# A change to a kernel

A Trainium2 kernel in Tile. Each change is traced through the code before it is run; then its result is given, and at the end why.

## The inputs

From the reference program:

~~~python
D_MODEL = 1024
BATCH = 1
SEQ = 512
DEPTH = 1
MIX_WIDTH = 512
FOX_HEAD_DIM = 64
FOX_HEADS = MIX_WIDTH // FOX_HEAD_DIM
FOX_BLOCK = 128
HGRN_KEY_DIM = 64
HGRN_HEADS = MIX_WIDTH // HGRN_KEY_DIM
HGRN_VAL_DIM = MIX_WIDTH // HGRN_HEADS
HGRN_CHUNK = 64
RWKV_HEAD_DIM = 64
RWKV_HEADS = MIX_WIDTH // RWKV_HEAD_DIM
RWKV_DECAY_RANK = 64
RWKV_ICLR_RANK = 64
RWKV_VRES_RANK = 32
RWKV_GATE_RANK = 128
RWKV_LN_EPS = 64e-5
N_BRANCH = 3
D_FF = 2816
CONV_WIDTH = 3
NORM_EPS = 1e-6
MASK_VALUE = -1e30
LOG_FLOOR = 1e-30
FOX_SIZES = (MIX_WIDTH, MIX_WIDTH, MIX_WIDTH, FOX_HEADS)
HGRN_SIZES = (MIX_WIDTH, MIX_WIDTH, MIX_WIDTH, MIX_WIDTH)
RWKV_SIZES = (MIX_WIDTH, MIX_WIDTH, MIX_WIDTH, RWKV_DECAY_RANK, RWKV_ICLR_RANK, RWKV_GATE_RANK)
GATE_SIZES = (D_MODEL, D_MODEL, D_MODEL)
GROUP_SIZES = (sum(FOX_SIZES), sum(HGRN_SIZES), sum(RWKV_SIZES), sum(GATE_SIZES))
N_IN = sum(GROUP_SIZES)
kernel_name = 'hybrid_fox_hgrn2_rwkv7_block'
_first_inputs = setup_inputs
~~~

The reference program's inputs, by name, type and shape:

~~~text
x: float32 [1, 512, 1024]
c: float32 [1, 1024]
w_ada: float32 [1, 1024, 6144]
b_ada: float32 [1, 6144]
norm1_g: float32 [1, 1024]
norm2_g: float32 [1, 1024]
w_in: float32 [1, 1024, 8456]
fox_b_f: float32 [1, 8]
fox_q_gain: float32 [1, 64]
fox_k_gain: float32 [1, 64]
hgrn_lb: float32 [1, 512]
hgrn_o_gain: float32 [1, 64]
rwkv_mu: float32 [1, 1792]
rwkv_w0: float32 [1, 512]
rwkv_w2: float32 [1, 64, 512]
rwkv_a0: float32 [1, 512]
rwkv_a2: float32 [1, 64, 512]
rwkv_g2: float32 [1, 128, 512]
rwkv_k_k: float32 [1, 512]
rwkv_k_a: float32 [1, 512]
rwkv_r_k: float32 [1, 8, 64]
rwkv_ln_w: float32 [1, 512]
rwkv_ln_b: float32 [1, 512]
rwkv_vres_down: float32 [0, 1024, 32]
rwkv_vres_mu: float32 [0, 32]
rwkv_v0: float32 [0, 512]
rwkv_v2: float32 [0, 32, 512]
w_branch: float32 [1, 3, 512, 1024]
w_out: float32 [1, 1024, 1024]
w_up: float32 [1, 1024, 5632]
conv_w: float32 [1, 3, 5632]
conv_b: float32 [1, 5632]
w_down: float32 [1, 2816, 1024]
~~~

## The kernel

This version passes the check below. Parts that the changes do not touch are left out, as marked.

~~~python
import math
from contextlib import ExitStack
import concourse.bass as bass
import concourse.tile as tile
from concourse import mybir
from concourse._compat import with_exitstack
F32 = mybir.dt.float32
F32R = mybir.dt.float32r
I32 = mybir.dt.int32
AF = mybir.ActivationFunctionType
ALU = mybir.AluOpType
AX = mybir.AxisListType
PSUM = bass.MemoryType.PSUM
DRAM = bass.MemoryType.DRAM
D, S, W, DFF = 1024, 512, 512, 2816
FOX0, HG0, RW0, GA0 = 0, 1544, 3592, 5384
EXPM = math.exp(-0.5)
CONST_COLS = [("ident", 128), ("gmask0", 128), ("gmask1", 128), ("bones", 128),
              ("hind32", 32), ("half16", 2), ("nhalf32", 2), ("id64", 64), ("sel8", 8), ("i16", 256), ("causal", 512)]
CONST_OFF, _o = {}, 0
for _n, _w in CONST_COLS:
    CONST_OFF[_n] = (_o, _o + _w)
    _o += _w
NCONST = _o
LEVELS = (1, 2, 4, 8, 16, 32)
ROWS = [("b_ada", 48), ("norm1_g", 8), ("norm2_g", 8), ("rwkv_mu", 14), ("rwkv_w0", 4), ("rwkv_a0", 4),
# ... lines 27 to 32 left out
NROWS = _o
NFIRST = 56
@with_exitstack
def block_kernel(ctx: ExitStack, tc: tile.TileContext, I, out, dbg=None, upto=99):
    nc = tc.nc
    sync, v, s, g, pe = nc.sync, nc.vector, nc.scalar, nc.gpsimd, nc.tensor
    P = 128
    cp = ctx.enter_context(tc.tile_pool(name="c", bufs=1))
    hp = ctx.enter_context(tc.tile_pool(name="h", bufs=1))
    wp = ctx.enter_context(tc.tile_pool(name="w", bufs=3))
    bp = ctx.enter_context(tc.tile_pool(name="b", bufs=1))
    uvp = ctx.enter_context(tc.tile_pool(name="uv", bufs=2))
    dp = ctx.enter_context(tc.tile_pool(name="d", bufs=1, space=DRAM))
    psm = ctx.enter_context(tc.tile_pool(name="psm", bufs=3, space=PSUM))
    psb = ctx.enter_context(tc.tile_pool(name="psb", bufs=5, space=PSUM))
    NP2 = 62
    WB = (3, 6, 6)
    NF = 3
    NRW = 10
    AI, TI, NT = 1, 2, 4
    FIRST = [RW0 + 12 * P, RW0 + 4 * P, RW0, RW0 + 8 * P]
    LO_POOL = 4
    LAT = (0.9, 1.65)
    MORDER = (1, 0, 2)
    cnt = [0]
    def nm(n):
        cnt[0] += 1
        return f"{n}_{cnt[0]}"
    def T2(n, shape=(P, 512), dt=F32):
        return bp.tile(list(shape), dt, tag="p2", bufs=NP2, name=nm(n))
    def small(n, shape, bufs=2):
        return bp.tile(list(shape), F32, tag="sm_" + n, bufs=bufs, name=nm(n))
    clk = [0.0]
    def mm(o, lhsT, rhs, start=True, stop=True):
        n = rhs.free_size() if hasattr(rhs, "free_size") else math.prod(rhs.shape[1:])
        if rhs.dtype == F32R:
            clk[0] += n / 2400
        else:
            half = (0.5 if lhsT.shape[0] <= 64 else 1.0) * (0.25 if math.prod(lhsT.shape[1:]) <= 32 else 1.0)
            clk[0] += half * max(0.17, n / 600)
        return pe.matmul(o, lhsT=lhsT, rhs=rhs, start=start, stop=stop)
    def transpose(o, i, idn):
        clk[0] += 0.11 if i.shape[0] > 64 else 0.07
        pe.transpose(o, i, idn)
    avail = {}
    def need(*keys):
        for k in keys:
            while k not in avail:
                yield None
        t = max(avail[k][0] for k in keys) - clk[0]
        if t > 0:
            yield t
        return [avail[k][1] for k in keys]
    def post(key, val, lat=0.0):
        avail[key] = (clk[0] + lat, val)
    def run(streams):
        live = [[gen, 0.0, False] for gen in streams]
        while live:
            done = False
            for st in live:
                if st[1] > clk[0] + 1e-9:
                    continue
                c0, n0 = clk[0], len(avail)
                try:
                    lat = next(st[0])
                except StopIteration:
                    live.remove(st)
                    done = True
                    break
                if lat is None and c0 == clk[0] and n0 == len(avail):
                    continue
                lat = lat or 0.0
                st[1] = clk[0] + (lat * LAT[0] + LAT[1] if lat else 0.0)
                done = True
                break
            if not done:
                later = [st[1] for st in live if st[1] > clk[0] + 1e-9]
                assert later, "streams wait for each other"
                clk[0] = min(later)
    def PSM():
        return psm.tile([P, 512], F32, tag="mm", name=nm("mm"))
    def PSB():
        return psb.tile([P, 512], F32, tag="br", name=nm("br"))
    def dump(name, ap_sb, ap_dram):
        if dbg is not None and name in dbg:
            sync.dma_start(ap_dram(dbg[name]), ap_sb)
    def bc(ap, axis, shape):
        return ap.unsqueeze(axis).broadcast_to(list(shape))
    def as3(t, b):
        return t.rearrange("p (a b) -> p a b", b=b)
    con = cp.tile([P, NCONST], F32, name="con")
    lmask = cp.tile([P, 5, 32], I32, name="lmask")
    last = {}
    def behind(key, emit):
        if key in last:
            with tc.issue_after(last[key]):
                r = emit()
        else:
            r = emit()
        last[key] = r.ins
        return r
    def first_dma(o, i):
        behind("dma", lambda: sync.dma_start(o, i))
    crow = cp.tile([8, P], F32, name="crow")
    first_dma(crow, I["c"].rearrange("l (a b) -> (l a) b", b=P))
    first_dma(con[:, 0:P], I["consts"][:, 0:P])
    def K(n):
        a, b = CONST_OFF[n]
        return con[:, a:b]
    ident = K("ident")
    neghalf = cp.tile([P, 64], F32, name="neghalf")
    g.memset(neghalf, -0.5)
    ones = cp.tile([P, P], F32, name="ones")
    g.memset(ones, 1.0)
    cols = cp.tile([P, NROWS], F32, name="cols")
    def C(n, j=0, k=1):
        o = ROW_OFF[n] + j
        return cols[:, o:o + k]
# ... lines 151 to 169 left out
    def put_rows(rows, first):
        a, b = (0, NFIRST) if first else (NFIRST, NROWS)
        ps = PSB()
        pe.transpose(ps[:, 0:b - a], rows[0:b - a, :], ident[0:b - a, 0:b - a])
        v.tensor_copy(cols[:, a:b], ps[:, 0:b - a])
    modc = cp.tile([P, 48], F32, name="modc")
    def ada_load(j, start=False):
        raws = []
        for k in range(8):
            raw = T2("ada")
            (first_dma if start else sync.dma_start)(raw, I["w_ada"][0, k * P:(k + 1) * P, j * 512:(j + 1) * 512])
            raws.append(raw)
        return raws
# ... lines 183 to 210 left out
    cb = cp.tile([P, 8, 32], F32, name="cb")
    v.tensor_copy(cb, bc(cs, 2, [P, 8, 32]))
    sel = cp.tile([P, 1], F32, name="sel")
    v.tensor_reduce(out=sel, in_=ident.rearrange("p (a b) -> p a b", b=32)[:, :, 0], axis=AX.X, op=ALU.add)
    def ada_put(j, ps):
        v.tensor_tensor(out=modc[:, 4 * j:4 * j + 4], in0=ps[:, 0:4], in1=C("b_ada", 4 * j, 4), op=ALU.add)
    def ada_first(j):
        ps = PSB()
        for k in range(8):
            q = k % 4
            mm(ps[32 * q:32 * q + 32, :], cb[:, k, :], ada_raw[j][k], k < 4, k >= 4)
        part = T2("adap")
        s.activation(part, ps, AF.Copy)
        ps = PSB()
        for q in range(4):
            last["ada"] = mm(ps[:, q:q + 1], part[:, q * P:(q + 1) * P], sel).ins
        ada_put(j, ps)
    def rstd_of(ss, n, eps, dst, w):
        g.tensor_scalar(out=dst, in0=ss, scalar1=1.0 / n, scalar2=eps, op0=ALU.mult, op1=ALU.add)
        last["rstd"] = g.tensor_tensor(out=dst, in0=dst, in1=neghalf[:, :w], op=ALU.pow).ins
    hhi = hp.tile([P, 8, 512], F32R, tag="hhi", name="hhi")
    hlo = hp.tile([P, 8, 512], F32R, tag="hlo", name="hlo")
    def norm_stats(xs):
        ss = small("ss", [P, 2], 4)
        for hf in range(2):
            junk = T2("junk")
            last["sq"] = s.activation(junk, xs[hf], AF.Square, accum_out=ss[:, hf:hf + 1]).ins
        v.tensor_tensor(out=ss[:, 0:1], in0=ss[:, 0:1], in1=ss[:, 1:2], op=ALU.add)
        r = small("r", [P, 1], 4)
        rstd_of(ss[:, 0:1], D, 1e-6, r, 1)
        return r
    def norm_scale(xs, r):
        pair = []
        for hf in range(2):
            t = T2("xn")
            last["xn"] = v.tensor_scalar_mul(t, xs[hf], r).ins
            pair.append(t)
        return pair
    def normed(xs):
        return norm_scale(xs, norm_stats(xs))
    def modulation(sc, gname, sc_j, ks):
        v.scalar_tensor_tensor(out=sc[:, ks], in0=modc[:, sc_j + ks.start:sc_j + ks.stop], scalar=1.0,
                               in1=C(gname, ks.start, ks.stop - ks.start), op0=ALU.add, op1=ALU.mult)
    def turned(xn, tts, k):
        ps = PSB()
        for i, tt in enumerate(tts):
            pe.transpose(ps[:, i * P:(i + 1) * P], xn[tt][k // 4][:, (k % 4) * P:(k % 4 + 1) * P], ident)
        return ps
    def modulated(ps, tts, k, sc, sh_j, hi, lo):
        n = len(tts) * P
        tsl = slice(tts[0] * P, tts[0] * P + n)
        hf32 = T2("hf")
        last["mod"] = s.activation(hf32[:, :n], ps[:, :n], AF.Identity, bias=modc[:, sh_j + k:sh_j + k + 1], scale=sc[:, k:k + 1]).ins
        last["hi"] = v.tensor_copy(hi[:, k, tsl], hf32[:, :n]).ins
        v.tensor_tensor(out=lo[:, k, tsl], in0=hf32[:, :n], in1=hi[:, k, tsl].bitcast(F32), op=ALU.subtract)
    nld = [0]
    def split(raw, shape, leng):
        hi = wp.tile(list(shape), F32R, tag="whi", bufs=WB[1], name=nm("whi"))
        lo = wp.tile(list(shape), F32R, tag="wlo", bufs=WB[2], name=nm("wlo"))
        with tc.issue_after(last["hi"]), tc.issue_after(last["mod"]):
            s.activation(hi, raw, AF.Copy)
            (g if leng == "g" else v).tensor_tensor(out=lo, in0=raw, in1=hi.bitcast(F32), op=ALU.subtract)
        return hi, lo
    def load(src, r0, nr, c0, ncol):
        nld[0] += 1
        sh = [P, nr // P, ncol]
        raw = wp.tile(sh, F32, tag="raw", bufs=WB[0], name=nm("raw"))
        sync.dma_start(raw, src[r0:r0 + nr, c0:c0 + ncol].rearrange("(k p) n -> p k n", p=P))
        return split(raw, sh, "g" if nld[0] % LO_POOL == 0 else "v")
    def load4(src, c0, hf):
        hi, lo = load(src, hf * 512, 512, c0, P)
        return [(hi[:, k, :], lo[:, k, :]) for k in range(4)]
    def load8(src, c0):
        return load4(src, c0, 0) + load4(src, c0, 1)
    def mm3(ps, lh, ll, rh, rl, first, last):
        mm(ps, lh, rh, first, False)
        mm(ps, lh, rl, False, False)
        mm(ps, ll, rh, False, last)
    ALLT = list(range(4))
# ... lines 290 to 302 left out
    def fsplit(i):
        hi, lo = T2("fwh", [P, 4, P], F32R), T2("fwl", [P, 4, P], F32R)
        s.activation(hi, fraw[i], AF.Copy)
        v.tensor_tensor(out=lo, in0=fraw[i], in1=hi.bitcast(F32), op=ALU.subtract)
        return [(hi[:, k, :], lo[:, k, :]) for k in range(4)]
    def fmm(i, k):
        mm3(fps[i], fw[i][k][0], fw[i][k][1], hhi[:, k, :], hlo[:, k, :], k == 0, k == 7)
# ... lines 310 to 336 left out
    HS = [slice(0, 64), slice(64, 128)]
    Q = [slice(32 * q, 32 * q + 32) for q in range(4)]
    def chunk_tokens(src, dst):
        ps = PSB()
        for tt in range(4):
            transpose(ps[:, tt * P:(tt + 1) * P], src[:, tt * P:(tt + 1) * P], ident)
        for par in range(2):
            pv = ps[HS[par]].rearrange("p (c e b) -> p c e b", e=2, b=64)
            for hh in range(2):
                for d in dst:
                    s.activation(d(hh, par), pv[:, :, hh, :], AF.Copy)
    def chunk_channels(src):
        ps = PSB()
        for i in range(4):
            transpose(ps[:, i * P:(i + 1) * P], src[:, 2 * i:2 * i + 2, :].rearrange("p a b -> p (a b)"), ident)
        pv = ps.rearrange("p (i e t) -> p i e t", e=2, t=64)
        return [(hh, par, pv[HS[par], :, hh, :]) for hh in range(2) for par in range(2)]
    def by_par(t, hh, par):
        return t[HS[hh]].rearrange("p (i two t) -> p i two t", two=2, t=64)[:, :, par, :]
    def head_rstd(pss, n, eps, dst):
        v.tensor_scalar(out=dst, in0=pss, scalar1=1.0 / n, scalar2=eps, op0=ALU.mult, op1=ALU.add)
        g.tensor_tensor(out=dst, in0=dst, in1=neghalf[:, :dst.shape[-1]], op=ALU.pow)
    def head_spread(rn):
        rnx = T2("rnx")
        v.tensor_copy(as3(rnx, 64), bc(rn, 2, [P, 8, 64]))
        return rnx
    def head_bcast(rnx):
        psr = PSB()
        for tt in range(4):
            transpose(psr[:, tt * P:(tt + 1) * P], rnx[:, tt * P:(tt + 1) * P], ident)
        return psr
# ... lines 368 to 380 left out
    def split2(t):
        hi, lo = T2("shi", dt=F32R), T2("slo", dt=F32R)
        s.activation(hi, t, AF.Copy)
        v.tensor_tensor(out=lo, in0=t, in1=hi.bitcast(F32), op=ALU.subtract)
        return hi, lo
# ... lines 386 to 396 left out
    def hgrn(gi):
        sig, q = yield from need(("hf", gi), ("hq", gi))
        gate = T2("gate")
        v.tensor_scalar(out=gate, in0=sig, scalar1=omlb[:, gi:gi + 1], scalar2=lb[:, gi:gi + 1],
# ... lines 401 to 407 left out
        yield 3.5
        psd = yield from head_sums([pr])
        dg = small("dg", [P, 8])
        for hh in range(2):
# ... lines 412 to 419 left out
        for li, m in enumerate(LEVELS):
# ... lines 421 to 446 left out
            yield 2.0
        vi, = yield from need(("hi", gi))
        VM = [T2("VM", [P, 8, 64]) for _ in range(2)]
        kt = T2("ktok", [P, 8, 64])
# ... lines 451 to 457 left out
        AQ = [a, T2("AQ", [P, 8, 64])]
# ... lines 459 to 487 left out
        on = T2("on", [P, 8, 64])
        v.tensor_tensor(out=on, in0=as3(ps, 64), in1=bc(ss, 2, [P, 8, 64]), op=ALU.mult)
        yield 1.0
        og, = yield from need(("hg", gi))
        y = T2("yh")
        for hh, par, pv in chunk_channels(on):
# ... lines 494 to 512 left out
    ncum = dp.tile([6, 8, 512], F32, name="ncum")
# ... lines 514 to 518 left out
    def fox_decay():
        ps = PSB()
        for ip, part in enumerate((hhi, hlo)):
            for k in range(8):
                q = k % 4
                mm(ps[32 * q:32 * q + 32, :], wf[:, k, :], part[:, k, :].bitcast(F32), ip == 0 and k < 4,
                   ip == 1 and k >= 4)
        fp = T2("fp")
        s.activation(fp, ps, AF.Copy)
        yield 6.0
        ps = PSB()
        mm(ps[0:8, :], K("sel8"), fp)
        z = T2("z", [8, 512])
        v.tensor_scalar(out=z, in0=ps[0:8, :], scalar1=C("fox_b_f")[0:8, :], scalar2=0.0, op0=ALU.add, op1=ALU.add)
        nz = T2("nz", [8, 512])
        v.scalar_tensor_tensor(out=nz, in0=z, scalar=-1.0, in1=z, op0=ALU.mult, op1=ALU.min)
        yield 1.5
        s.activation(nz, nz, AF.Exp)
        s.activation(nz, nz, AF.Ln, bias=1.0)
        yield 2.0
        v.scalar_tensor_tensor(out=z, in0=z, scalar=0.0, in1=nz, op0=ALU.min, op1=ALU.subtract)
        one = T2("one", [8, 512])
        g.memset(one, 1.0)
        cum = T2("ncum", [8, 512])
        v.tensor_tensor_scan(out=cum, data0=one, data1=z, initial=0.0, op0=ALU.mult, op1=ALU.add)
        for i in range(3):
            part, neg = T2("cpart", [8, 512], F32R), T2("cneg", [8, 512], F32R)
            v.tensor_copy(part, cum)
            v.tensor_scalar(out=neg, in0=part.bitcast(F32), scalar1=-1.0, scalar2=0.0, op0=ALU.mult, op1=ALU.add)
            if i < 2:
                v.tensor_tensor(out=cum, in0=cum, in1=part.bitcast(F32), op=ALU.subtract)
            sync.dma_start(ncum[i], part.bitcast(F32))
            sync.dma_start(ncum[3 + i], neg.bitcast(F32))
        yield 0.0
    def fox_evac(n, gi, ps):
        raw = T2(n)
        s.activation(raw, ps, AF.Copy)
        post((n, gi), raw, 1.0)
    def fox(gi):
        rn = small("qkr", [P, 2, 4, 2])
        raws = yield from need(("fq", gi), ("fk", gi))
        sqs = [T2("qsq") for _ in range(2)]
        for qi in range(2):
            s.activation(sqs[qi], raws[qi], AF.Square)
        yield 1.2
        pss = yield from head_sums(sqs)
        v.tensor_scalar(out=rn, in0=pss[:, :, :, 0:2], scalar1=1.0 / 64, scalar2=1e-6, op0=ALU.mult, op1=ALU.add)
        rn = rn.rearrange("p i q e -> p i (q e)")
        g.tensor_tensor(out=rn, in0=rn, in1=as3(neghalf[:, 0:16], 8), op=ALU.pow)
        A = [[T2("qk1", dt=F32R) for _ in range(2)] for _ in range(2)]
        B = [[T2("qk2", [70, 512], F32R) for _ in range(2)] for _ in range(2)]
# ... lines 570 to 575 left out
        for qi in range(2):
# ... lines 577 to 592 left out
            yield 0.0
        vc, = yield from need(("fv", gi))
        ps = PSB()
        for tt in range(4):
            transpose(ps[:, tt * P:(tt + 1) * P], vc[:, tt * P:(tt + 1) * P], ident)
        V = T2("fv")
# ... lines 599 to 601 left out
        for tt in range(4):
            n = (tt + 1) * P
            PTs, Ls = [], []
            for hh in range(2):
# ... lines 606 to 609 left out
                L = T2("L")
# ... lines 611 to 628 left out
            for hh in range(2):
# ... lines 630 to 632 left out
                PT = T2("PT")
# ... lines 634 to 651 left out
        raw, hi, lo = T2("w2", [64, 512]), T2("w2h", dt=F32R), T2("w2l", [64, 512], F32R)
# ... lines 653 to 659 left out
    bones = cp.tile([P, P], F32R, name="bonesr")
    onesr = cp.tile([P, P], F32R, name="onesr")
    g2s = []
    def prep():
        yield 10.0
        with tc.issue_after(last["hi"]):
            v.tensor_copy(bones, K("bones"))
            v.tensor_copy(onesr, ones)
        yield 30.0
        g2s.extend(split2(g2))
        yield 0.0
    ones64 = cp.tile([P, 64], F32, name="ones64")
# ... lines 672 to 701 left out
    def f2(ap):
        return ap.rearrange("p a b -> p (a b)")
    def dview(t, off, dims):
        flat = t if len(t.shape) == 1 else t.rearrange("a b -> (a b)")
        base = flat[0:1]
        return bass.AP(base.tensor, base.offset + off, dims)
    def rwkv_a(gi):
        gs = slice(gi * P, (gi + 1) * P)
        if gi > 1:
            yield from need(("chained", gi - 2))
        L1, kx = yield from need(("rwa", 0), ("rk", gi))
        def lowrank(ps, i):
            mm(ps, w2s[i][0][:, gs], L1[i], True, False)
            mm(ps, w2s[i][1][:, gs], L1[i][0:64, :], False, True)
# ... lines 716 to 726 left out
        rn = small("rn", [P, 8])
        pss = yield from head_sums([sq])
        v.tensor_scalar_max(rn.rearrange("p (q e) -> p q e", e=2), pss[:, 0, :, 0:2], 1e-24)
        g.tensor_tensor(out=rn, in0=rn, in1=neghalf[:, 0:8], op=ALU.pow)
# ... lines 731 to 750 left out
        yield 2.5
        rx, vx = yield from need(("rr", gi), ("rv", gi))
        wc = small("wc", [P, 8], 2)
        g.tensor_copy(wc, as3(cum, 64)[:, :, 63])
        AR, BK = [], []
# ... lines 756 to 770 left out
        G, BT = [[None, None], [None, None]], []
# ... lines 772 to 782 left out
        d1 = dp.tile([8 * 8320], F32, tag="d1", bufs=2, name=nm("d1"))
# ... lines 784 to 788 left out
        XZ = T2("XZ", [64, 2, 16, 16])
        X = XZ[:, 0, :, :]
# ... lines 791 to 798 left out
        UV = uvp.tile([P, 8, 2, 64], F32, tag="UV", bufs=2, name=nm("UV"))
        chunk_tokens(vx, [lambda hh, par: UV[HS[1 - hh], par::2, hh, :]])
        yield 1.5
        R = [T2("R", [P, 4, 2, 64]) for _ in range(2)]
# ... lines 803 to 821 left out
            yield 0.5
        g.tensor_copy(XZ[:, 1, :, :], X.rearrange("p i j -> p j i"))
        d2 = dp.tile([2, 8 * 2048], F32, tag="d2", bufs=2, name=nm("d2"))
        Xc = T2("Xc", [P, 2, 8, 16])
        for x in range(2):
            sync.dma_start(d2[x].rearrange("(s e) -> s e", e=256), XZ[:, x].rearrange("p i j -> p (i j)"))
            sync.dma_start(Xc[:, x], dview(d2, x * 8 * 2048, [[16, 128], [2048, 8], [1, 16]]))
        yield 5.0
        XZ16 = T2("XZ16", [P, 2, 8, 32])
        v.tensor_tensor(out=XZ16.rearrange("p x c (b j) -> p (x c) b j", b=2),
                        in0=Xc.rearrange("p x c j -> p (x c) j").unsqueeze(2).broadcast_to([P, 16, 2, 16]),
                        in1=K("half16").unsqueeze(1).unsqueeze(3).broadcast_to([P, 16, 2, 16]), op=ALU.mult)
        yield 0.7
        ps = PSB()
        for c in range(8):
            for q in range(4):
                mm(ps[Q[q], c * 32:c * 32 + 32], G[q // 2][c // 4][Q[q], c % 4, 32 * (q % 2):32 * (q % 2) + 32], XZ16[Q[q], 0, c, :])
        Y16 = T2("Y16", [P, 8, 32])
        s.activation(Y16, ps[:, 0:256].rearrange("p (c j) -> p c j", j=32), AF.Copy)
        yield 0.6
        ps = PSB()
        for c in range(8):
            for q in (0, 2):
                mm(ps[Q[q], c * 32:c * 32 + 32], XZ16[Q[q], 1, c, :], Y16[Q[q], c, :])
            for q in range(4):
                mm(ps[Q[q], 256 + c * 32:256 + c * 32 + 32], Y16[Q[q], c, :], XZ16[Q[q], 1, c, :])
        XZ32 = T2("XZ32", [P, 2, 8, 32])
        psv = ps.rearrange("p (x c j) -> p x c j", x=2, j=32)
        v.tensor_tensor(out=XZ32[:, 1], in0=XZ16[:, 1], in1=psv[:, 1], op=ALU.subtract)
        for q in (0, 2):
            v.tensor_tensor(out=XZ32[Q[q], 0], in0=XZ16[Q[q], 0], in1=psv[Q[q], 0], op=ALU.subtract)
        yield 0.8
        Z64 = T2("Z64", [P, 8, 64])
        v.tensor_tensor(out=Z64.rearrange("p c (b j) -> p c b j", b=2), in0=bc(XZ32[:, 1], 2, [P, 8, 2, 32]),
                        in1=K("nhalf32").unsqueeze(1).unsqueeze(3).broadcast_to([P, 8, 2, 32]), op=ALU.mult)
        ps = PSB()
        for c in range(8):
            for hh in range(2):
                mm(ps[Q[2 * hh + 1], c * 32:c * 32 + 32], G[hh][c // 4][Q[2 * hh], c % 4, 32:64], XZ32[Q[2 * hh], 0, c, :])
        Y32 = T2("Y32", [P, 8, 32])
        for hh in range(2):
            s.activation(Y32[Q[2 * hh + 1]], ps[Q[2 * hh + 1], 0:256].rearrange("p (c j) -> p c j", j=32), AF.Copy)
        yield 0.8
        ps = PSB()
        for c in range(8):
            for hh in range(2):
                mm(ps[Q[2 * hh], c * 32:c * 32 + 32], Y32[Q[2 * hh + 1], c, :], XZ32[Q[2 * hh + 1], 1, c, :])
        for hh in range(2):
            s.activation(Z64[Q[2 * hh], :, 32:64], ps[Q[2 * hh], 0:256].rearrange("p (c j) -> p c j", j=32), AF.Copy)
        for hf in range(2):
            ps = PSB()
            for cl in range(4):
                transpose(ps[:, cl * P:(cl + 1) * P], f2(BK[hf][:, cl]), ident)
            for hh in range(2):
                s.activation(G[hh][hf][:, :, 0:64], ps.rearrange("p (c e k) -> p c e k", e=2, k=64)[:, :, hh, :], AF.Copy)
        yield 1.0
        W = T2("W", [P, 8, 64])
        for hf in range(2):
            ps = PSB()
            for cl in range(4):
                for hh in range(2):
                    mm(ps[HS[hh], cl * P:(cl + 1) * P], Z64[HS[hh], hf * 4 + cl, :], f2(R[hf][HS[hh], cl]))
            pv = ps.rearrange("p (c x k) -> p c x k", x=2, k=64)
            v.tensor_copy(W[:, hf * 4:hf * 4 + 4, :], pv[:, :, 0, :])
            for hh in range(2):
                s.activation(UV[HS[hh], hf * 4:hf * 4 + 4, hh, :], pv[HS[hh], :, 1, :], AF.Copy)
        post(("A", gi), (G, AR, UV, W, wc, bv), 1.2)
        yield 0.0
    def rwkv_b(gi):
        gs = slice(gi * P, (gi + 1) * P)
        (G, AR, UV, W, wc, bv), = yield from need(("A", gi))
        MT = T2("MT", [P, 8, 64])
        for hf in range(2):
            ps = PSB()
            for cl in range(4):
                for hh in range(2):
                    hs = HS[hh]
                    mm(ps[hs, cl * P:(cl + 1) * P], W[hs, hf * 4 + cl, :], G[hh][hf][hs, cl, :])
            pv = ps.rearrange("p (c x k) -> p c x k", x=2, k=64)
            v.tensor_tensor(out=MT[:, hf * 4:hf * 4 + 4, :], in0=pv[:, :, 0, :], in1=bc(K("id64"), 1, [P, 4, 64]), op=ALU.add)
            v.tensor_tensor(out=AR[hf][:, :, 1, :], in0=pv[:, :, 1, :], in1=AR[hf][:, :, 1, :], op=ALU.add)
        ST = T2("ST", [P, 8, 64])
        ps = PSB()
        for c in range(7):
            for hh in range(2):
                mm(ps[HS[hh], c * 64:(c + 1) * 64], G[hh][c // 4][:, c % 4, 0:64], UV[:, c, hh, :])
        v.tensor_tensor(out=ST[:, 1:, :], in0=as3(ps, 64)[:, 0:7, :], in1=bc(wc[:, 0:7], 2, [P, 7, 64]), op=ALU.mult)
        yield 1.2
        for c in range(1, 7):
            ps = PSB()
            for hh in range(2):
                mm(ps[HS[hh], 0:64], MT[HS[hh], c, :], ST[HS[hh], c, :])
            v.scalar_tensor_tensor(out=ST[:, c + 1, :], in0=ps[:, 0:64], scalar=wc[:, c:c + 1], in1=ST[:, c + 1, :],
                                   op0=ALU.mult, op1=ALU.add)
            yield 0.4
        pso = PSB()
        for hh in range(2):
            hs = HS[hh]
            for c in range(1, 8):
                mm(pso[hs, c * 64:(c + 1) * 64], AR[c // 4][hs, c % 4, 1, :], ST[hs, c, :], c == 1, False)
        for hh in range(2):
            for c in range(8):
                mm(pso[HS[hh], c * 64:(c + 1) * 64], G[hh][c // 4][:, c % 4, 64:128], UV[:, c, hh, :], False, c == 7)
        ot = T2("ot", [P, 8, 64])
        s.activation(ot, as3(pso, 64), AF.Copy)
        yield 0.8
        post(("chained", gi), None)
        sm = small("gsum", [P, 8])
        v.tensor_reduce(out=sm, in_=ot, axis=AX.X, op=ALU.add, negate=True)
        v.tensor_scalar(out=sm, in0=sm, scalar1=1.0 / 64, scalar2=0.0, op0=ALU.mult, op1=ALU.add)
        xc = T2("gxc", [P, 8, 64])
        v.tensor_tensor(out=xc, in0=ot, in1=bc(sm, 2, [P, 8, 64]), op=ALU.add)
        yield 2.0
        sq = T2("gsq", [P, 8, 64])
        s.activation(sq, xc, AF.Square)
        yield 0.7
        vr = small("gvar", [P, 8])
        v.tensor_reduce(out=vr, in_=sq, axis=AX.X, op=ALU.add)
        head_rstd(vr, 64, 64e-5, vr)
        yield 1.5
        v.tensor_tensor(out=xc, in0=xc, in1=bc(vr, 2, [P, 8, 64]), op=ALU.mult)
        yield 0.7
        sgl, = yield from need(("rg", 0))
        y = T2("yr")
        for hh, par, pv in chunk_channels(xc):
            s.activation(by_par(y, hh, par), pv, AF.Identity, scale=C("rwkv_ln_w", gi)[HS[hh]], bias=C("rwkv_ln_b", gi)[HS[hh]])
        psg = PSB()
        mm3(psg, g2s[0][:, gs], g2s[1][:, gs], sgl[0], sgl[1], True, True)
        yield 1.2
        v.tensor_tensor(out=y, in0=y, in1=bv, op=ALU.add)
        v.tensor_tensor(out=y, in0=y, in1=psg, op=ALU.mult)
        yield 1.2
        dump("yr", y, lambda d: d[gi * P:(gi + 1) * P, :])
        post(("y", 2, gi), y, 0.0)
    gt1 = [T2("gt1") for _ in range(2)]
    gt2 = [T2("gt2") for _ in range(2)]
    mg = []
    def proj(c0, evac, *arg, after=None):
        def compute(w):
            ps = PSM()
            for k in range(8):
                mm3(ps, w[k][0], w[k][1], hhi[:, k, :], hlo[:, k, :], k == 0, k == 7)
                yield 0.0
            evac(*arg, ps)
        return lambda: load8(w_in, c0), compute, after, 2
    def gate_evac(key, ps):
        t = T2("gt")
        s.activation(t, ps, AF.Sigmoid)
        post(key, t)
    def ysplit(i):
        def compute(_):
            for k in range(4):
                y, = yield from need(("y", i, k))
                hi, lo = T2("yhi", dt=F32R), T2("ylo", dt=F32R)
                s.activation(hi, y, AF.Copy)
                (g if k % 2 else v).tensor_tensor(out=lo, in0=y, in1=hi.bitcast(F32), op=ALU.subtract)
                post(("ys", i, k), (hi, lo))
        return lambda: None, compute, [("y", i, k) for k in range(4)], 0
    mhl, wo = [], []
    wo_raw = []
    def wo_load(k):
        def compute(_):
            for q in range(2):
                wo_raw.append(T2("wo"))
                sync.dma_start(wo_raw[-1], I["w_out"][0, k * P:(k + 1) * P, q * 512:(q + 1) * 512])
            yield 0.0
        return lambda: None, compute, [("gate", MORDER[2], k)], 0
    def wo_split(k):
        def compute(_):
            for q in range(2):
                raw = wo_raw[2 * k + q]
                hi, lo = T2("wohi", dt=F32R), T2("wolo", dt=F32R)
                s.activation(hi, raw, AF.Copy)
                (g if q else v).tensor_tensor(out=lo, in0=raw, in1=hi.bitcast(F32), op=ALU.subtract)
                wo.append((hi, lo))
            yield 0.0
        return lambda: None, compute, [("gate", MORDER[2], 7)], 0
    def merge(i, mt, first, final):
        def compute(w):
            whi, wlo = w
            y = []
            for k in range(4):
                y += yield from need(("ys", i, k))
            ps = PSM()
            for k in range(4):
                mm3(ps, whi[:, k, :], wlo[:, k, :], y[k][0], y[k][1], k == 0, k == 3)
                yield 0.0
            gt, = yield from need(("gate", i, mt))
            if first:
                mg.append(T2("mg"))
                v.tensor_tensor(out=mg[mt], in0=ps, in1=gt, op=ALU.mult)
            else:
                v.tensor_tensor(out=gt, in0=ps, in1=gt, op=ALU.mult)
                (v if final else g).tensor_tensor(out=mg[mt], in0=mg[mt], in1=gt, op=ALU.add)
            if final:
                hi, lo = T2("mhi", dt=F32R), T2("mlo", dt=F32R)
                s.activation(hi, mg[mt], AF.Copy)
                v.tensor_tensor(out=lo, in0=mg[mt], in1=hi.bitcast(F32), op=ALU.subtract)
                mhl.append((hi, lo))
        return lambda: load(I["w_branch"][0, i], 0, 512, mt * P, P), compute, [("y", i, k) for k in range(4)] + [("gate", i, mt)], 1
    def ada_stream():
        yield 100.0
        todo = [(j, k) for j in (6, 7, 8, 9, 4, 5, 10, 11) for k in range(8)]
        raws = []
        for n, (j, k) in enumerate(todo):
            while len(raws) < min(n + 3, len(todo)):
                jj, kk = todo[len(raws)]
                raws.append(T2("ada"))
                sync.dma_start(raws[-1], I["w_ada"][0, kk * P:(kk + 1) * P, jj * 512:(jj + 1) * 512])
            if n == 0:
                yield 3.0
            if k == 0:
                acc = T2("adac")
                v.tensor_scalar(out=acc, in0=raws[n], scalar1=cs[:, 0:1], scalar2=0.0, op0=ALU.mult, op1=ALU.add)
            else:
                v.scalar_tensor_tensor(out=acc, in0=raws[n], scalar=cs[:, k:k + 1], in1=acc, op0=ALU.mult, op1=ALU.add)
            yield 3.0
            if k < 7:
                continue
            if 6 <= j < 10:
                pss = yield from head_sums([acc], "ones32")
                v.tensor_tensor(out=modc[:, 4 * j:4 * j + 4], in0=pss[:, 0, :, 0], in1=C("b_ada", 4 * j, 4), op=ALU.add)
            else:
                bb = T2("bb")
                sync.dma_start(bb, I["b_ada"][0:1, j * 512:(j + 1) * 512].partition_broadcast(P)[:, 0, :])
                ps = PSB()
                for i, part in enumerate(split2(acc)):
                    mm(ps, onesr, part, i == 0, i == 1)
                dst = (gt1 if j < 6 else gt2)[j % 2]
                v.tensor_tensor(out=dst, in0=ps, in1=bb, op=ALU.add)
            yield 3.0
    def big(jobs):
        def pick():
            for i, job in enumerate(jobs):
                if all(k in avail for k in job[2]):
                    del jobs[i]
                    return job, job[0]()
            return None
        queue = []
        def ahead():
            while sum(job[3] for job, _ in queue[1:]) < 4 and len(queue) < 6:
                p = pick()
                if p is None:
                    break
                queue.append(p)
        while jobs or queue:
            ahead()
            if not queue:
                yield None
                continue
            cur = queue[0]
            yield from cur[0][1](cur[1])
            queue.pop(0)
            yield 0.0
    def proj_rest(i, n, j):
        def compute(_):
            for k in range(4, 8):
                fmm(i, k)
                yield 0.0
            rwkv_evac(n, j, fps[i])
        return lambda: None, compute, [], 0
    jobs = [proj_rest(i, n, j) for i, (n, j) in enumerate((("rwa", 12), ("rk", 4), ("rr", 0), ("rv", 8))[:NF])]
    for gi in range(4):
        def gate(n):
            return [(n, gi - 1)] if gi else []
        for n, j in (("rk", 4 + gi), ("rr", gi), ("rv", 8 + gi))[0 if gi else NF - 1:]:
            jobs.append(proj(RW0 + j * P, rwkv_evac, n, j, after=gate("rwkv_a")))
        for n, o in (("hf", 512), ("hq", 0), ("hi", 1024), ("hg", 1536)):
            jobs.append(proj(HG0 + o + gi * P, hgrn_evac, n, gi, after=gate("hgrn")))
        if gi == 0:
            jobs.append(proj(RW0 + 13 * P, rwkv_evac, "rg", 13, after=[]))
        for n, o in (("fq", 0), ("fk", 512), ("fv", 1024)):
            jobs.append(proj(FOX0 + o + gi * P, fox_evac, n, gi, after=gate("fox")))
    first, late = True, [("fox", 3)]
    for i in MORDER:
        jobs.append(ysplit(i))
        for mt in range(8):
            jobs.append(proj(GA0 + i * D + mt * P, gate_evac, ("gate", i, mt), after=late))
            if i == MORDER[2]:
                jobs.append(wo_load(mt))
        late = late + [("y", i, k) for k in range(4)]
        for mt in range(8):
            if i == MORDER[2]:
                jobs.append(wo_split(mt))
            jobs.append(merge(i, mt, first, i == MORDER[2]))
        first = False
    def each(f):
        for gi in range(4):
            post((f.__name__, gi), None)
            yield from f(gi)
    def foxes():
        yield from fox_decay()
        yield from each(fox)
    run([each(rwkv_b), each(rwkv_a), each(hgrn), foxes(), prep(), ada_stream(), big(jobs)])
    for k in range(8):
        dump("mg", mg[k], lambda d: d[k * P:(k + 1) * P, :])
    x1 = [mg[2 * tt:2 * tt + 2] for tt in range(4)]
    for tt in range(4):
        for hf in range(2):
            sync.dma_start(x1[tt][hf], I["x"][0, tt * P:(tt + 1) * P, hf * 512:(hf + 1) * 512])
    h2 = [hp.tile([P, 8, 512], F32R, tag=n, name="h2" + n) for n in ("hhi", "hlo")]
    sc2 = small("sc2", [P, 8], 1)
    modulation(sc2, "norm2_g", 32, slice(0, 8))
    xn = [None] * 4
    def out_mm(ps, tt, q, k):
        tsl = slice(tt * P, (tt + 1) * P)
        mm3(ps, mhl[k][0][:, tsl], mhl[k][1][:, tsl], wo[2 * k + q][0], wo[2 * k + q][1], k == 0, k == 7)
    def out_evac(ps, tt, q):
        t = T2("t1")
        v.tensor_tensor(out=t, in0=ps, in1=gt1[q], op=ALU.mult)
        xs = x1[tt][q]
        (v if tt == 3 else g).tensor_tensor(out=xs, in0=xs, in1=t, op=ALU.add)
        if q == 1:
            xn[tt] = normed(x1[tt])
    def norm_half(i):
        tts = [2 * i, 2 * i + 1]
        for k in range(8):
            ps = turned(xn, tts, k)
            hf32 = T2("hf")
            tsl = slice(i * 256, i * 256 + 256)
            s.activation(hf32[:, 0:256], ps[:, 0:256], AF.Identity, bias=modc[:, 24 + k:25 + k], scale=sc2[:, k:k + 1])
            v.tensor_copy(h2[0][:, k, tsl], hf32[:, 0:256])
            (g if k % 2 else v).tensor_tensor(out=h2[1][:, k, tsl], in0=hf32[:, 0:256], in1=h2[0][:, k, tsl].bitcast(F32),
                                              op=ALU.subtract)
    tiles = [(tt, q) for tt in range(4) for q in range(2)]
    pss = [PSM() for _ in range(3)]
    for k in range(8):
        for ps, (tt, q) in zip(pss, tiles):
            out_mm(ps, tt, q, k)
    for ps, (tt, q) in zip(pss, tiles):
        out_evac(ps, tt, q)
    for i, (tt, q) in enumerate(tiles[3:]):
        ps = PSM()
        for k in range(8):
            out_mm(ps, tt, q, k)
        out_evac(ps, tt, q)
        if (tt, q) == (2, 1):
            norm_half(0)
    for tt in range(4):
        for q in range(2):
            dump("x1", x1[tt][q], lambda d: d[tt * P:(tt + 1) * P, q * 512:(q + 1) * 512])
    cw_rows = T2("cw_rows", [44, 4, 128])
    s.dma_start(cw_rows[:, 0:3, :], I["conv_w"][0].rearrange("w (j p) -> j w p", p=P))
    s.dma_start(cw_rows[:, 3, :], I["conv_b"][0].rearrange("(j p) -> j p", p=P))
    cw = cp.tile([P, 4, 44], F32, name="cw")
    ps = PSB()
    for i in range(4):
        pe.transpose(ps[:, i * 44:(i + 1) * 44], cw_rows[:, i, :], ident[0:44, 0:44])
    v.tensor_copy(cw, as3(ps[:, 0:176], 44))
    w_up = I["w_up"][0]
    def up_mm(w, ps, tsl):
        for k in range(8):
            mm3(ps[:, tsl], w[k][0], w[k][1], h2[0][:, k, tsl], h2[1][:, k, tsl], k == 0, k == 7)
    begun = []
    for jj in (0, 22, 1):
        begun.append((load8(w_up, jj * P), PSM()))
        up_mm(*begun[-1], slice(0, 256))
    norm_half(1)
    for b in begun:
        up_mm(*b, slice(256, 512))
    ACT = []
    for j in range(22):
        us = []
        for part in range(2):
            jj = part * 22 + j
            if begun:
                ps = begun.pop(0)[1]
            else:
                w = load8(w_up, jj * P)
                ps = PSM()
                up_mm(w, ps, slice(0, 512))
            u = T2("u")
            s.activation(u, ps, AF.Identity, scale=cw[:, 2, jj:jj + 1], bias=cw[:, 3, jj:jj + 1])
            v.scalar_tensor_tensor(out=u[:, 1:], in0=ps[:, :511], scalar=cw[:, 1, jj:jj + 1], in1=u[:, 1:], op0=ALU.mult, op1=ALU.add)
            v.scalar_tensor_tensor(out=u[:, 2:], in0=ps[:, :510], scalar=cw[:, 0, jj:jj + 1], in1=u[:, 2:], op0=ALU.mult, op1=ALU.add)
            us.append(u)
        sg = T2("sg")
        s.activation(sg, us[1], AF.Sigmoid)
        v.tensor_tensor(out=us[1], in0=us[1], in1=sg, op=ALU.mult)
        v.tensor_tensor(out=us[0], in0=us[0], in1=us[1], op=ALU.mult)
        ahi, alo = T2("ahi", dt=F32R), T2("alo", dt=F32R)
        s.activation(ahi, us[0], AF.Copy)
        v.tensor_tensor(out=alo, in0=us[0], in1=ahi.bitcast(F32), op=ALU.subtract)
        ACT.append((ahi, alo))
    acc = [PSM() for _ in range(3)] + [PSB() for _ in range(5)]
    w_down = I["w_down"][0]
    KT = 19
    def down_mm(k, q, tt, w):
        tsl = slice(tt * P, (tt + 1) * P)
        mm3(acc[tt * 2 + q], ACT[k][0][:, tsl], ACT[k][1][:, tsl], w[0][:, 0, :], w[1][:, 0, :], k == 0, k == 21)
    for k in range(KT):
        for q in range(2):
            w = load(w_down, k * P, P, q * 512, 512)
            for tt in range(4):
                down_mm(k, q, tt, w)
    ws = [[load(w_down, k * P, P, q * 512, 512) for k in range(KT, 22)] for q in range(2)]
    for q in range(2):
        for tt in range(4):
            for k in range(KT, 22):
                down_mm(k, q, tt, ws[q][k - KT])
            t = T2("t2")
            v.tensor_tensor(out=t, in0=acc[tt * 2 + q], in1=gt2[q], op=ALU.mult)
            v.tensor_tensor(out=t, in0=x1[tt][q], in1=t, op=ALU.add)
            sync.dma_start(out[0, tt * P:(tt + 1) * P, q * 512:(q + 1) * 512], t)
def _constants(np):
    i = np.arange(128)
    c = {}
    c["ident"] = np.eye(128)
    sp, tp = i[:, None] % 64, i[None, :] % 64
    rho = i[None, :] >= 64
    m = np.where(rho, sp <= tp, sp < tp).astype(np.float64)
    off = (i[:, None] % 64) // 16 != (i[None, :] % 64) // 16
    for hh in range(2):
        own = (i[:, None] // 64 == hh) & (i[None, :] < 64)
        c[f"gmask{hh}"] = np.where(own & ~off, 0.0, m)
    c["half16"] = (i[:, None] % 32) // 16 == np.arange(2)[None, :]
    c["nhalf32"] = -((i[:, None] % 64) // 32 == np.arange(2)[None, :]).astype(np.float64)
    c["bones"] = (i[:, None] // 64) == (i[None, :] // 64)
    c["hind32"] = (i[:, None] // 64) == np.arange(32)[None, :]
    c["id64"] = (i[:, None] % 64) == np.arange(64)[None, :]
    c["sel8"] = (i[:, None] % 32) == np.arange(8)[None, :]
    c["i16"] = np.broadcast_to(np.eye(16).reshape(1, 256), (128, 256))
    c["causal"] = np.concatenate([np.zeros((128, 384)), np.where(i[None, :] > i[:, None], -1e30, 0.0)], axis=1)
    con = np.concatenate([np.asarray(c[n], np.float32).reshape(128, w) for n, w in CONST_COLS], axis=1)
    masks = []
    s_, t_ = i[:, None] % 64, np.arange(32)[None, :]
    for mm in LEVELS[:5]:
        masks.append((s_ // (2 * mm) == t_ // mm) & (s_ % (2 * mm) < mm))
    return np.ascontiguousarray(con), np.ascontiguousarray(np.concatenate(masks, axis=1).astype(np.int32))
_INS = ['x', 'c', 'w_ada', 'b_ada', 'norm1_g', 'norm2_g', 'w_in', 'fox_b_f', 'fox_q_gain', 'fox_k_gain',
        'hgrn_lb', 'hgrn_o_gain', 'rwkv_mu', 'rwkv_w0', 'rwkv_w2', 'rwkv_a0', 'rwkv_a2', 'rwkv_g2',
        'rwkv_k_k', 'rwkv_k_a', 'rwkv_r_k', 'rwkv_ln_w', 'rwkv_ln_b', 'w_branch', 'w_out', 'w_up',
        'conv_w', 'conv_b', 'w_down']
def kernel(**inputs):
    import numpy as _np
    import concourse.bacc as _bacc
    import concourse.tile as _tile
    from concourse import mybir as _mybir
    from concourse.bass_utils import run_bass_kernel_spmd as _run
    nc = _bacc.Bacc("TRN2", target_bir_lowering=False, num_devices=1)
    arrays, aps = {}, {}
    feeds = {n: _np.ascontiguousarray(inputs[n]) for n in _INS}
    feeds["consts"], feeds["masks"] = _constants(_np)
    for name, a in feeds.items():
        arrays[f"in_{name}_dram"] = a
        aps[name] = nc.dram_tensor(f"in_{name}_dram", a.shape, _mybir.dt.from_np(a.dtype), kind="ExternalInput").ap()
    out = nc.dram_tensor("out_0_dram", (1, S, D), F32, kind="ExternalOutput").ap()
    with _tile.TileContext(nc) as tc:
        block_kernel(tc, aps, out)
    r = _run(nc, [arrays], core_ids=[0])
    return r.results[0]["out_0_dram"]
~~~

## The check

Each version is built for the chip and then run in the instruction-level simulator with its race detector on. The run must end, and the outputs must be finite and agree with the reference within bounds. A version can fail by a data race, a semaphore race, a deadlock, NaN or inf, wrong values, a read of memory that it has not written, or a refusal by the build. The simulator fills memory that was never written with NaN and refuses most reads of bytes that still belong to an earlier tile. Tile gives a tile its slot at its first write; tiles of one tag take their slots in the order in which the code first writes them, while other ready work may be reordered; a deadlock over slots is found when the kernel is built.

## Change 1, to the kernel above

~~~diff
--- before.py
+++ after.py
@@ -1020,7 +1020,7 @@
                 mhl.append((hi, lo))
         return lambda: load(I["w_branch"][0, i], 0, 512, mt * P, P), compute, [("y", i, k) for k in range(4)] + [("gate", i, mt)], 1
     def ada_stream():
-        yield 100.0
+        yield from need(("fox", 3))
         todo = [(j, k) for j in (6, 7, 8, 9, 4, 5, 10, 11) for k in range(8)]
         raws = []
         for n, (j, k) in enumerate(todo):
@@ -1029,13 +1029,13 @@
                 raws.append(T2("ada"))
                 sync.dma_start(raws[-1], I["w_ada"][0, kk * P:(kk + 1) * P, jj * 512:(jj + 1) * 512])
             if n == 0:
-                yield 3.0
+                yield 1.0
             if k == 0:
                 acc = T2("adac")
                 v.tensor_scalar(out=acc, in0=raws[n], scalar1=cs[:, 0:1], scalar2=0.0, op0=ALU.mult, op1=ALU.add)
             else:
                 v.scalar_tensor_tensor(out=acc, in0=raws[n], scalar=cs[:, k:k + 1], in1=acc, op0=ALU.mult, op1=ALU.add)
-            yield 3.0
+            yield 1.0
             if k < 7:
                 continue
             if 6 <= j < 10:
@@ -1049,7 +1049,7 @@
                     mm(ps, onesr, part, i == 0, i == 1)
                 dst = (gt1 if j < 6 else gt2)[j % 2]
                 v.tensor_tensor(out=dst, in0=ps, in1=bb, op=ALU.add)
-            yield 3.0
+            yield 1.0
     def big(jobs):
         def pick():
             for i, job in enumerate(jobs):
~~~

### Trace

1. The diff, hunk by hunk.
 - Hunk 1: `yield 100.0` becomes `yield from need(("fox", 3))`. The 64 `w_ada` loads, the `adac` sums, `head_sums` and the writes of `modc`, `gt1`, `gt2` move to another place in the emitted program. Tags: p2 (62 slots), PSUM `br` (5), the unseen tags of `head_sums`.
 - Hunk 2: two `yield 3.0` become `yield 1.0`, so the steps are closer together.
 - Hunk 3: the same for the yield after each `j`.

2. Can the new wait block for ever? `need` yields None until the key is in `avail`. `each(fox)` runs `post((f.__name__, gi), None)`, so ("fox", 3) is posted when fox(3) starts. The key is the one in `late`. A None with no progress makes `run` `continue` to the next stream. No stream waits for `ada_stream`, as it posts nothing. Closed: the assertion "streams wait for each other" gains no cycle.

3. Does `need` return cleanly? With one key, `t = avail[k][0] - clk[0]` is at most 0, so it returns `[None]`, which is discarded. Closed.

4. Are `modc`, `gt1`, `gt2` written before they are read? `modc[:, 24..39]` comes from j = 6..9, and is first read by `modulation(sc2, "norm2_g", 32, ...)` and `norm_half`, both after `run(...)`. `gt1` is first read in `out_evac`, `gt2` in the last loop. `run` loops `while live`, so all 64 steps are emitted first. Closed by that loop.

5. Loop trips. n = 0: three raws are allocated (`min(0 + 3, 64)`), one yield, then k = 0 writes `acc`. n = 31: `raws` reaches 34; k = 7 of j = 9 goes to `head_sums`. n = 63: `min(66, 64)` adds nothing; j = 11 writes gt2[1]. Indices are unchanged. The yields alter no operand, so legality for engines is as written in these lines: VectorE with at most one PSUM input.

6. Does moving the matmuls open two groups in one bank? `mm(ps, onesr, part, i == 0, i == 1)` has no yield between its two trips, and `ps` is its own `br` tile. `onesr` is written in `prep` after 10 units of yields, on a clock stream of its own; is it emitted before j = 4? The first use of `onesr` here is n = 39, after fox(3) began and 40 further yields of 0.9 + 1.65 = 2.55 each, about 102. `prep` waits 10.65 and 28.65. Closed.

7. Slots of p2: how many tiles must coexist at the end? `wo` holds 8 x 2 x 2 = 32, `mhl` 16, `mg` 8, as they are read after `run`: 56. With four gates 60 of 62. The `ys` tiles (8) and the gates would exceed this, but the matmuls, multiplications and additions of later merges need no new p2 slot, so those can run ahead and free them.

8. Could `ada_stream` outlive the last merge? At j = 11 it needs `acc`, `bb`, `shi`, `slo` together, with three gates written: 56 + 3 + 4 = 63, over 62. That would be a deadlock if all of `mhl` were emitted before. With the last `mhl` pair still to come, 54 + 7 = 61 fits. So the emission order decides.

9. Lengths from fox(3) on. `ada_stream`: 1 + 64 + 8 = 73 yields of 2.55, 186, plus overshoot, from `big` of up to one `mm3` (0.64) each, plus the waits of `head_sums` (left out): roughly 200 to 225. `big`: 24 gate projections of 24 x 512/2400 = 5.12 make 123, 24 merges of 2.56 make 61, in total 184, none of it able to start before ("fox", 3). On top, the clock carries the PE work of fox(3) and of whatever is left of hgrn and rwkv, partly left out. Merges of branch 2 also wait for the last rwkv `y`. The sum probably passes 225, but the margin is narrow.

10. Pressure in the middle. Up to three raws, `acc`, `bb`, two halves and the gates written so far now sit beside 8 gate tiles, 16 `wo` raws and 8 `mg`, that is 32 + 9 = 41, leaving about 21 for streams in flight. Before fox(3) the change lowers pressure, as the `ada` raws and `gt1`, `gt2` are absent. The streams' own count cannot be formed from the printed lines.

11. Weighing. Values, data order and PSUM groups are unchanged; Tile generates the waits. The one fault that could be met is a slot deadlock at build, if the last `adac` or its halves are emitted after the last merge. The riskiest new access is the j = 11 `split2(acc)`, kept safe by 184 of gated `big` work plus the remaining streams. The forecast is a pass, with deadlock as the serious rival.

Verdict before the run: it passes the check (chance of passing: 60 in 100).

### Result

The version deadlocked.

~~~text
DeadlockException: Deadlock detected!
Tile whi_1868_8696 (needed by I-8698, InstActivation from kernel.py::271) is waiting for a slot of tag 'whi' of pool 'w' (bufs=6); all of that tag's slots are held by whi_1825_8437, whi_1828_8443, whi_1832_8474, whi_1835_8480, whi_1839_8511, whi_1842_8517.
Tile raw_1881_8749 (needed by I-8750, InstDMACopy from kernel.py::278) is waiting for a slot of tag 'raw' of pool 'w' (bufs=3); all of that tag's slots are held by raw_1867_8694, raw_1870_8700, raw_1878_8743.
Tile slo_1764_8075 (needed by I-8077, InstTensorTensor from kernel.py::384) is waiting for a slot of tag 'p2' of pool 'b' (bufs=62); all of that tag's slots are held by adac_1681_7811, bb_1761_8071, gt1_138_520, gt1_139_521, gt2_140_522, mg_1336_6255, mg_1348_6297, mg_1367_6433, mg_1379_6484, mg_1393_6553, mg_1403_6610, mg_1419_6694, mg_1423_6716, mhi_1682_7815, mhi_1686_7837, mhi_1692_7863, mhi_1723_7939, mhi_1734_7975, mhi_1745_8011, mhi_1752_8039, mhi_1759_8067, mlo_1683_7816, mlo_1687_7838, mlo_1693_7864, mlo_1724_7940, mlo_1735_7976, mlo_1746_8012, mlo_1753_8040, mlo_1760_8068, shi_1763_8 [cut]
Tile mm_1778_8190 (needed by I-8191, InstMatmult from kernel.py::73) is waiting for a slot of tag 'mm' of pool 'psm' (bufs=3); all of that tag's slots are held by mm_1766_8093, mm_1767_8094, mm_1768_8095.
If the tiles on a line above must be live at the same time, raise bufs= for their tag or give some of them another tag.
  line 1269, in kernel: with _tile.TileContext(nc) as tc:
~~~

## Trying a fix

Step 8 already found this fault. In the p2 line, `bb_1761` and `shi_1763` follow `mlo_1760`, the last merged half. One gt2 tile is held, so j = 11 needs a 63rd slot for `slo_1764`. The list is cut. `bb` need not be live during the split, so it can be allocated after the matmuls.

~~~diff
--- before.py
+++ after.py
@@ -1043,9 +1043,9 @@
                 v.tensor_tensor(out=modc[:, 4 * j:4 * j + 4], in0=pss[:, 0, :, 0], in1=C("b_ada", 4 * j, 4), op=ALU.add)
             else:
-                bb = T2("bb")
-                sync.dma_start(bb, I["b_ada"][0:1, j * 512:(j + 1) * 512].partition_broadcast(P)[:, 0, :])
                 ps = PSB()
                 for i, part in enumerate(split2(acc)):
                     mm(ps, onesr, part, i == 0, i == 1)
+                bb = T2("bb")
+                sync.dma_start(bb, I["b_ada"][0:1, j * 512:(j + 1) * 512].partition_broadcast(P)[:, 0, :])
                 dst = (gt1 if j < 6 else gt2)[j % 2]
                 v.tensor_tensor(out=dst, in0=ps, in1=bb, op=ALU.add)
~~~

At j = 11 the split holds 56 tiles for the output product, three gate vectors, `acc`, `shi` and `slo`: 62 of 62. `bb` can then take the slot of `acc`, and the last gt2 tile one freed by the matmuls. The DMA does not move `clk`, so the other emission order stays. The margin is zero at `slo`, and the output phase, with 60 tiles held, could hide a second deadlock; the passing kernel entered it with the same 60. Chance of passing: 77 in 100.

The patched version passed the check.

The run confirms that the split of j = 11 fits once `bb` comes after it; the patched version was not run on a chip. The patch cures the fault and keeps the whole change. The bias load can now take its slot only after both halves have theirs. No line yet orders the stream before the last merge: were all merges emitted before the split of j = 10, two `raws` would make 56 + 2 + 2 + 3 = 63. A wait in the last merge is another place to mend.

## Why change 1 failed

Tiles that must be live at the same time may not exceed the `bufs` of their tag; the check's text and the message's last advice give the rule. Nothing frees a slot here, as `mhl` and `wo` stay until the `out_mm` calls and `mg` becomes `x1`. Before the change, `yield 100.0` gave the stream a fixed, early start, and its pass shows that the last split had its slots before all of `mhl` was live, since otherwise the same sum of 63 would have stopped the build.

On a chip. The build stops while the instructions are being ordered, so no program exists and nothing reaches a chip.

The trace in hindsight. Step 8 had the sum: "56 + 3 + 4 = 63, over 62". Step 9 then set it aside: "The sum probably passes 225, but the margin is narrow". Its own recountable figures gave no margin: 73 x 2.55 = 186 for `ada_stream`, without overshoot or the waits of `head_sums`, against 184 for the gated `big` jobs. The balance was supplied by the PE work of other streams, partly left out.

No line orders the end of `ada_stream` before the last merge; only the emission clock decides which comes first, in the patched version too. That was visible in the printed code. Step 11's "kept safe by 184 of gated `big` work" therefore names no protecting line. Nor did the trace ask whether all four tiles had to be live together: `bb` is read only by the last addition of its j, and could come after the split.

Step 6 undercounts: before the first `onesr` use there are 1 + 40 + 4 = 45 yields, about 115, without the waits of `head_sums`; its conclusion stands.

To carry over. When a stream that allocates from a shared tag is started later, add up that tag at the point where the other streams' long-lived tiles are all written. If the sum exceeds `bufs`, look for a line that orders the two or for a tile that can be allocated later, and do not accept an estimate of emission times that comes out near a tie.
